# A change to a kernel

A Trainium2 kernel in raw Bass. Each change is traced through the code before it is run; then its result is given, and at the end why.

## The inputs

From the reference program:

~~~python
D_MODEL = 1024
BATCH = 1
SEQ = 512
DEPTH = 2
GRID_W = 64
CTX_LEN = 256
NORM_EPS = 1e-6
ROPE_BASE = 10000.0
N_MOD = 6
MLA_HEADS = 8
MLA_Q_LORA = 384
MLA_KV_LORA = 256
MLA_NOPE = 64
MLA_ROPE = 32
MLA_V = 64
MLA_WIDTH = MLA_HEADS * MLA_V
MLA_SCALE = (MLA_NOPE + MLA_ROPE) ** -0.5
ATTN_Q_BLOCK = 128
POOL_WINDOWS = (2, 4, 8, 16)
POOL_GROUPS = 4
POOL_GROUP_DIM = 128
POOL_WIDTH = POOL_GROUPS * POOL_GROUP_DIM
SWA_Q_HEADS = 8
SWA_KV_HEADS = 2
SWA_HEAD_DIM = 64
SWA_WINDOW = 128
SWA_BLOCK = 128
SWA_WIDTH = SWA_Q_HEADS * SWA_HEAD_DIM
SWA_SCALE = SWA_HEAD_DIM ** -0.5
N_BRANCHES = 3
IN_SPLITS = (MLA_Q_LORA, MLA_KV_LORA, MLA_ROPE, POOL_WIDTH, SWA_Q_HEADS * SWA_HEAD_DIM, SWA_KV_HEADS * SWA_HEAD_DIM, SWA_KV_HEADS * SWA_HEAD_DIM, N_BRANCHES * D_MODEL)
IN_OFFSETS = tuple(sum(IN_SPLITS[:j]) for j in range(len(IN_SPLITS) + 1))
IN_WIDTH = IN_OFFSETS[-1]
N_EXPERTS = 64
TOP_K = 8
N_GROUPS = 8
TOPK_GROUPS = 4
D_EXPERT = 256
D_SHARED = 256
~~~

## The kernel

This version passes the check below. Parts that the changes do not touch are left out, as marked.

~~~python
from contextlib import ExitStack
import concourse.bass as bass
from concourse import mybir
F32, F32R, BF16, I32 = mybir.dt.float32, mybir.dt.float32r, mybir.dt.bfloat16, mybir.dt.int32
ALU, ACT, AX = mybir.AluOpType, mybir.ActivationFunctionType, mybir.AxisListType
P = 128
D, DEPTH, SEQ, CTX = 1024, 2, 512, 256
DK = D // P
TOK = CTX + SEQ
NT, CT = TOK // P, CTX // P
EPS = 1e-6
QL, KVL, ROPE, POOLW, SWQ, SWKV = 384, 256, 32, 512, 512, 128
OFF_CQ, OFF_CKV, OFF_U, OFF_QS, OFF_KS, OFF_G = 0, 384, 672, 1184, 1696, 1952
HEADS, NOPE, VD, HD = 8, 64, 64, 64
# ... lines 15 to 18 left out
E, DE, TOPK, GROUPS, KEEP = 64, 256, 8, 8, 4
ROUTED = 2.5
NEG = -1e30
UW = 800
UC, UL = 8, 8 + CTX + 16
# ... lines 24 to 38 stand in the diff
MASK, MASK2 = 640, 512
def active(l):
    return list(range(NT)) if l < DEPTH - 1 else list(range(CT, NT))
def max_blocks(l):
    return (len(active(l)) * P * TOPK + E * (P - 1)) // P
# ... lines 44 to 47 left out
        self.kind, self.args, self.drain, self.slot, self.fill, self.count = kind, args, drain, slot, fill, count
def make_plan():
    jobs, names, panels = [], {}, []
    counts = {"act": 0, "dve": 0}
    def add(kind, *args, drain=None, panel=None):
        if drain is None:
            jobs.append(Job(kind, args, None, None, None, None))
            return
        counts[drain] += 1
        n = counts["act"] + counts["dve"]
        job = Job(kind, args, drain, (n - 1) % 3, n, counts[drain])
        jobs.append(job)
        names[(kind,) + args] = job
        for p in (panel if isinstance(panel, list) else [panel] if panel else []):
            if not panels or all(q[0] != p for q in panels):
                panels.append([p, job])
            for q in panels:
                if q[0] == p:
                    q[1] = job
    def modulation(l, p, *between):
        add("modr", l, p, drain="act", panel=("mod", l, p))
        for kind, args, kw in between:
# ... lines 70 to 102 left out
    for l in range(DEPTH):
        A = active(l)
# ... lines 105 to 150 left out
        for which in ("gt1", "A2", "B2"):
            for s in streams:
                add("bc", l, which, s, drain="act")
        for i, t in enumerate(A):
            add("o", l, t, drain="dve", panel=[("wo", l, 0), ("wo", l, 1)])
            if i:
                add("f", l, A[i - 1], drain="act")
        for s in streams:
            add("bc", l, "gt2", s, drain="act")
        add("f", l, A[-1], drain="act")
# ... lines 161 to 174 stand in the diff
        add("moe", l)
# ... lines 176 to 184 stand in the diff
    with ExitStack() as stack:
        def sb(name, n, dt=F32, rows=P):
            return stack.enter_context(nc.sbuf_tensor(name, [rows, n], dt))
        def sem(name):
            return stack.enter_context(nc.semaphore(name))
# ... lines 190 to 195 left out
        HT = region("region_h", 6144)
        Q = region("region_q", 6144)
        K = region("region_k", 6144)
        VY = region("region_v", 6144)
        C = region("region_c", 4608)
        ring = region("ring", RING * SLOT)
        con = sb("con", NCONST)
        masks = sb("masks", MASK + MASK2, BF16)
        def cst(name, rows=P):
            a, b = CONSTS[name]
            return con[0:rows, a:b]
        ident = cst("ident")
# ... lines 208 to 210 left out
        vecT = sb("vecT", DEPTH * NVEC)
        modT = sb("modT", DEPTH * 96)
        AB = sb("AB", DEPTH * 32)
# ... lines 214 to 230 stand in the diff
        den, rden = sb("den", 16), sb("rden", 16)
        def split_view(name, n):
            return nc.alloc_sbuf_tensor_at(f"{name}_split", [P, n], F32R, offset=start[name])[:]
# ... lines 234 to 281 left out
        BC["gt2", 0], BC["gt2", 1] = BC["gt1", 0], BC["gt1", 1]
        fb = C[:, 0:2048].rearrange("p (a n) -> p a n", a=2)
        junk = C[:, 2048:3072]
# ... lines 285 to 307 stand in the diff
        filled = sem("filled")
        drained = {"act": sem("drained_act"), "dve": sem("drained_dve")}
        s_x, s_xs, s_xr = sem("s_x"), sem("s_xs"), sem("s_xr")
        s_csm, s_css = sem("s_csm"), sem("s_css")
        ssq_ready, var_ready, rstd_ready, xn_ready = sem("ssq_ready"), sem("var_ready"), sem("rstd_ready"), sem("xn_ready")
        pre_ssq, pre_var, pre_rstd, summed = sem("pre_ssq"), sem("pre_var"), sem("pre_rstd"), sem("summed")
        rms_rec, rms_sqrt, cn_ready = sem("rms_rec"), sem("rms_sqrt"), sem("cn_ready")
# ... lines 315 to 322 left out
        w_ready, s_w = sem("w_ready"), [sem("s_w0"), sem("s_w1")]
        sh_silu, sh_ready, s_sh = sem("sh_silu"), sem("sh_ready"), [sem("s_sh0"), sem("s_sh1")]
        setup_dve, s_zero, tab_ready = sem("setup_dve"), sem("s_zero"), sem("tab_ready")
        s_turns = sem("s_turns")
        cT_zero = sem("cT_zero")
        s_row, s_hz, s_acc1, sink_neg = sem("s_row"), sem("s_hz"), sem("s_acc1"), sem("sink_neg")
# ... lines 329 to 338 stand in the diff
            ins.then_inc(chain[e][0], 1)
            eng.wait_ge(chain[e][0], chain[e][1])
        def after(eng, *name):
            j = names[name]
            eng.wait_ge(drained[j.drain], j.count)
        def full(l, kind):
            return l < DEPTH - 1 or kind in ("ckv", "kr", "ks")
        def pview(ps, everything, rows=P):
# ... lines 347 to 364 left out
        def column(l, which, s, k):
            if which in ("A1", "A2"):
                at = l * 32 + (16 if which == "A2" else 0) + 2 * k + s
                return AB[:, at:at + 1]
            at = l * 96 + 2 * (8 * {"sh1": 0, "gt1": 2, "B2": 3, "gt2": 5}[which] + k) + s
            return modT[:, at:at + 1]
# ... lines 371 to 384 left out
        def split_piece(l, i):
            if i < 4:
                key, at = ("ks", l), 512 * i
            else:
                key, at = (("qs", l), 512 * (i - 4)) if i < 12 else (("u", l), 512 * (i - 12))
# ... lines 390 to 415 left out
        block = stack.enter_context(nc.Block())
        def loop_end(eng):
            eng.drain().then_inc(loops_done, 1)
# ... lines 419 to 424 stand in the diff
                at = 0
                for v in (b_mod, g_mix, g_ffn, pool_scale, g_mla_q, g_mla_kv):
                    rows = v.shape[1] // P
                    sp.dma_start(layer_vecs[l][at:at + rows, :], v[l].rearrange("(k p) -> k p", p=P)).then_inc(s_vecs[l], 16)
# ... lines 429 to 472 left out
            def load_panel(n):
                key, _ = panels[n]
# ... lines 475 to 486 left out
            for l in range(1, DEPTH):
                load_vectors(l)
# ... lines 489 to 494 stand in the diff
                load_until(("qs", l))
                sp.wait_ge(filled, names["yT", l, "m", NT - 1].fill)
                sp.dma_start(cs_s, rope_swa).then_inc(s_css, 16)
                load_until(("wo", l, 1))
                sp.wait_ge(filled, names["b", l, 3, 2, 1].fill)
                if l == 0:
                    sp.dma_start(XT[:, 0:CT, :], ctx[0].rearrange("(t p) d -> p t d", p=P)).then_inc(s_xr, 16)
                    sp.dma_start(XT[:, CT:NT, :], x[0].rearrange("(t p) d -> p t d", p=P)).then_inc(s_xr, 16)
                else:
# ... lines 504 to 510 stand in the diff
                    for g, w in enumerate((w_exp_gate, w_exp_up)):
                        sp.dma_start(wgu[s][:, g, :, :].rearrange("p k n -> p (k n)"),
                                     w[l][bass.ds(e, 1), :, :].rearrange("e (p k) n -> (e p) (k n)", p=P))\
                            .then_inc(sl[f"wgu{s}"], 16)
                def load_down(e, s):
                    sp.dma_start(wdn[s].rearrange("p c n -> p (c n)"),
                                 w_exp_down[l][bass.ds(e, 1), :, :].rearrange("e (p c) n -> (e p) (c n)", p=P))\
                        .then_inc(sl[f"wdn{s}"], 16)
                def expert(n):
                    return sp.value_load(tab[0:1, bass.ds(n, 1)], min_val=0, max_val=E - 1)
# ... lines 521 to 538 stand in the diff
                    sp.dma_start(BC["A2", 0], g_final.partition_broadcast(P)).then_inc(s_gfin, 16)
                for i, t in enumerate(A):
                    for a in range(2):
                        sp.dma_start(comb[i][:, a, :], ACC[a][t * P:t * P + P, :]).then_inc(s_comb[i], 16)
# ... lines 543 to 552 left out
        def _(pe):
            mm = nc.tensor.matmul
            def panel(key):
# ... lines 556 to 574 left out
            def weights2(l, what, col, n):
# ... lines 576 to 578 left out
                for k in range(DK):
                    _, at, high = split_piece(l, i0 + k // per)
# ... lines 581 to 583 left out
            def turn(ps, tiles):
                for at, t in tiles:
# ... lines 586 to 645 stand in the diff
            pe.wait_ge(s_con, 16)
            fills = []
            for job in jobs:
# ... lines 649 to 681 left out
                elif kind in ("cq", "ckv", "kr"):
                    l = a[0]
                    col, width, key = {"cq": (0, 384, "cq"), "ckv": (0, 288, "ckv"), "kr": (256, 288, "ckv")}[kind]
                    col += P * a[1] if len(a) > 1 else 0
                    w = chunks(panel((key, l)), DK, width)
                    rows = ROPE if kind == "kr" else P
# ... lines 688 to 881 left out
                elif kind == "tab":
                    after(pe, "end", a[0])
                    mm(ps[0:1, 0:TABN], onesb[0:E, 0:1], Gb[0:E, :], start=True, stop=True)
                    mm(ps[0:1, 128:128 + TABN], nbb[0:E, 0:1], Gb[0:E, :], start=True, stop=True)
                    last = mm(ps[0:1, 256:257], nbb[0:E, 0:1], onesb[0:E, 0:1], start=True, stop=True)
# ... lines 887 to 896 stand in the diff
        def _(act):
            A_ = nc.scalar.activation
# ... lines 899 to 902 left out
            def moe(l):
                sl = L[l]
                act.wait_ge(tab_ready, l + 1)
                n_blocks = act.value_load(tab[0:1, 2 * TABN:2 * TABN + 1], min_val=1, max_val=max_blocks(l))
                def tokens(s, count):
                    act.wait_ge(sl["tr_done"], count)
                    copy(xgT[:, s, 0:4, :], m_tr[:, 0:512].rearrange("p (k s) -> p k s", k=4)).then_inc(sl["xgT_a"], 1)
                def silu(s, count):
                    act.wait_ge(sl["gu_done"], count)
                    A_(s1[:, s, :], m_gu[s][:, 0:DE], ACT.Silu).then_inc(sl["silu_done"], 1)
                act.sem_inc(sl["y_a"], 1)
                tokens(0, 1)
                silu(0, 1)
                tokens(1, 2)
                with act.Fori(0, max_turns(l) // UNROLL) as m:
                    with act.If(UNROLL * m < n_blocks):
                        for r in range(UNROLL):
# ... lines 920 to 925 stand in the diff
                                act.wait_ge(sl[f"scat{1 - s}"], 16 * (UNROLL // 2 * m + r // 2 + 1))
                                copy(yb[:, 1 - s, 0:512], m_y[:, 0:512]).then_inc(sl["y_a"], 1)
            def weights_high(l, i):
                at = loaded(act, gate_key(l, i))
                if i == 0:
                    act.wait_ge(filled, names["yT", l, "s", NT - 1].fill)
# ... lines 932 to 936 left out
            for job in jobs:
# ... lines 938 to 1111 left out
                for i in split_now(kind, a) if kind != "qsp" else ():
                    key, at, high = split_piece(l, i)
# ... lines 1114 to 1120 left out
        def _(dve):
            vec = nc.vector
            tt, ts, stt = vec.tensor_tensor, vec.tensor_scalar, vec.scalar_tensor_tensor
            def link(ins):
                step("dve", dve, ins)
# ... lines 1126 to 1144 left out
            def route(l, t):
# ... lines 1146 to 1174 left out
                link(tt(t3, sc, t2, ALU.mult))
                link(vec.tensor_reduce(total, t3, AX.X, ALU.add))
                link(vec.reciprocal(inv, total))
# ... lines 1178 to 1248 stand in the diff
                    t = A[i]
                    if l < DEPTH - 1:
                        dve.wait_ge(pre_ssq, NT * l + i + 1)
                        inv_mean(ssq[:, t:t + 1], ssq[:, t:t + 1], D).then_inc(pre_var, 1)
# ... lines 1253 to 1259 left out
                for i, t in enumerate(A):
# ... lines 1261 to 1263 left out
                    tt(XT[:, t, :], XT[:, t, :], a[:, 0, :], ALU.add).then_inc(combined, 1)
                    if i:
                        finish(i - 1)
                finish(len(A) - 1)
            vec.memset(cT[:], 0.0).then_inc(cT_zero, 1)
# ... lines 1269 to 1275 stand in the diff
                mine = job.drain == "dve"
                l = a[0] if a else 0
                last = None
                if kind == "mod" and a == (0, 0):
                    dve.wait_ge(ssq_ready, norm_no(l, 0))
                    inv_mean(ssq[:, 0:NT], ssq[:, 0:NT], D).then_inc(var_ready, 1)
# ... lines 1282 to 1382 left out
                elif kind == "PV" and a[2] % HEADS == HEADS - 1:
                    _, br, i = a
# ... lines 1385 to 1400 left out
                elif kind == "b":
                    _, n2, b, cc = a
# ... lines 1403 to 1417 left out
                elif kind == "o":
# ... lines 1419 to 1430 left out
                    inv_mean(ssq[:, t:t + 1], ssq[:, t:t + 1], D).then_inc(var_ready, 1)
                    dve.wait_ge(rstd_ready, norm_no(l, n + 1))
                    if n >= 2:
                        after(dve, "f", l, active(l)[n - 2])
                        dve.wait_ge(s_h[n % 2], store_no(l, n) - 16)
                    fr = fb[:, n % 2, :]
# ... lines 1437 to 1455 stand in the diff
                    link(vec.tensor_reduce(endc[0:E, 8:9], endc[0:E, 1:1 + MAXB], AX.X, ALU.add))
                    last = vec.tensor_copy(nbb[0:E, 0:1], endc[0:E, 8:9])
                elif kind == "end":
                    link(vec.tensor_copy(endc[0:E, 9:10], ps[0:E, 0:1]))
                    last = ts(Gb[0:E, :], cst("iotan", E), endc[0:E, 9:10], None, ALU.is_ge)
# ... lines 1461 to 1467 stand in the diff
                    last = None
# ... lines 1469 to 1479 stand in the diff
                    dve.sem_inc(drained["dve"], 1)
                if kind == "T" and a[1] == "m" and a[2] in HALF:
                    k = HALF.index(a[2])
                    dve.wait_ge(h_high, DK * l + k + 1)
                    tt(h_lo[:, k, :], hT[:, k, :], h_hi[:, k, :], ALU.subtract).then_inc(h_low, 1)
                for i in split_now("S" if kind == "T" else kind, a) if kind in ("T", "qsp") else ():
                    _, at, high = split_piece(l, i)
# ... lines 1487 to 1489 left out
        def _(pool):
            gp = nc.gpsimd
            turns = s_turns
            def link(ins):
                step("pool", pool, ins)
# ... lines 1495 to 1509 left out
            for l in range(DEPTH):
# ... lines 1511 to 1515 left out
                for g in range(4):
# ... lines 1517 to 1528 left out
                    for start, n in ((UL, SEQ), (UC, CTX))[:2 if l < DEPTH - 1 else 1]:
                        for side in range(2):
                            v = w[:, start + side * (n - 8):start + side * (n - 8) + 8]
                            ins = gp.tensor_tensor(v, v, edge[:, side, :], ALU.mult)
                        link(ins)
                    for start, n in ((UL, SEQ), (UC, CTX))[:2 if l < DEPTH - 1 else 1]:
                        ins = gp.tensor_tensor(u[:, start:start + n], w[:, start:start + n], u[:, start:start + n], ALU.subtract)
                    ins.then_inc(pooled, 1)
                    pool.wait_ge(pooled, 4 * l + g + 1)
                for n, t in enumerate(A):
# ... lines 1539 to 1592 stand in the diff
                    a = comb[i]
                    pool.wait_ge(s_comb[i], 32 * (l + 1))
                    gp.tensor_tensor(a[:, 0, :], a[:, 0, :], a[:, 1, :], ALU.add).then_inc(summed, 1)
def constants():
    import numpy as np
    con = np.zeros((P, NCONST), np.float32)
    def put(name, v):
        a, b = CONSTS[name]
        con[:, a:b] = v
    i = np.arange(P)
    put("ident", np.eye(P))
    put("ones", 1.0)
# ... lines 1605 to 1616 stand in the diff
        for j in range(8):
            edges[g, 0, j] = w / (j + w // 2 - max(j - w // 2, 0))
# ... lines 1619 to 1625 stand in the diff
    def rope(dim):
        n = dim // 4
        t = np.arange(SEQ)
        inv = np.float32(10000.0) ** (-np.arange(n, dtype=np.float32) / np.float32(n))
        table = np.zeros((P, 2, SEQ), np.float32)
        for p in range(P):
            part, f = p % dim // n, p % n
            pos = (t // 64 if part < 2 else t % 64).astype(np.float32)
            ang = pos * inv[f]
# ... lines 1635 to 1641 stand in the diff
def kernel(**inputs):
    import numpy as np
    import concourse.bacc as bacc
# ... lines 1645 to 1655 left out
~~~

## The check

Each version is built for the chip and then run in the instruction-level simulator with its race detector on. The run must end, and the outputs must be finite and agree with the reference within bounds. A version can fail by a data race, a semaphore race, a deadlock, NaN or inf, wrong values, a read of memory that it has not written, or a refusal by the build. The simulator fills memory that was never written with NaN and refuses most reads of bytes that still belong to an earlier tile.

## Change 1, to the kernel above

~~~diff
--- before.py
+++ after.py
@@ -24,15 +24,16 @@
 MAXB = TOK // P
 TABN = 120
 UNROLL = 4
+DEPTH_W = 4
+LISTN = E * MAXB
 HROW = D + E
 RING, SLOT = 3, 4096
 NVEC = 73
 V_B, V_GM, V_GF, V_PS, V_GQ, V_GKV = 0, 48, 56, 64, 68, 71
 CONSTS = {}
 _at = 0
-for _name, _n in (("ident", 128), ("ones", 128), ("perm16", 128), ("perm8", 128), ("tri", 128), ("tokid", 3 * NT), ("sel2", 2),
-                  ("thr", MAXB), ("iotan", TABN), ("dummy", 1), ("negdummy", 1), ("edges", 64), ("lower", 64),
-                  ("slot1", TOK)):
+for _name, _n in (("ident", 128), ("ones", 128), ("perm16", 128), ("perm8", 128), ("tri", 128), ("sel2", 2),
+                  ("thr", MAXB), ("iotan", TABN), ("edges", 64), ("lower", 64), ("listbase", E)):
     CONSTS[_name] = (_at, _at + _n)
     _at += _n
 NCONST = _at
@@ -161,14 +162,14 @@
         for t in A:
             add("r", l, t, drain="act", panel=("router", l))
         for i, t in enumerate(A):
-            if i == len(A) - 1:
-                for u in A:
-                    add("pos", l, u, drain="dve")
+            add("sg", l, t, drain="dve", panel=("shgu", l))
+            if i < len(A) - 1:
+                add("pos", l, t, drain="dve")
+            if i == len(A) - 2:
+                add("pos", l, A[-1], drain="dve")
                 add("cnt", l, drain="dve")
                 add("end", l, drain="dve")
                 add("tab", l, drain="dve")
-                add("first", l)
-            add("sg", l, t, drain="dve", panel=("shgu", l))
             for u in A[i - 1:i] + (A[-1:] if i == len(A) - 1 else []):
                 add("sT", l, u, drain="act")
                 add("sd", l, u, drain="act", panel=("shd", l))
@@ -176,9 +177,11 @@
     return jobs, names, panels
 def build(nc, x, c, ctx, c_ctx, w_mod, b_mod, g_mix, g_ffn, w_in, g_mla_q, g_mla_kv, w_mla_uq, w_mla_ukv, w_pool,
           pool_scale, swa_sink, w_br_mla, w_br_pool, w_br_swa, w_out, w_router, router_bias, w_exp_gate, w_exp_up,
-          w_exp_down, w_sh_gate, w_sh_up, w_sh_down, g_final, consts, mask, rope_mla, rope_swa, out):
+          w_exp_down, w_sh_gate, w_sh_up, w_sh_down, g_final, consts, mask, rope_mla, rope_swa,
+          choice, nobody, out):
     H = nc.dram_tensor("h_rows", [TOK + P, HROW], F32, kind="Internal").ap()
     ACC = [nc.dram_tensor(f"acc{i}", [TOK + P, D], F32, kind="Internal").ap() for i in range(2)]
+    LISTS = [nc.dram_tensor(f"slot_list{l}", [P * LISTN, 1], I32, kind="Internal").ap() for l in range(DEPTH)]
     XS = nc.dram_tensor("x_saved", [TOK, D], F32, kind="Internal").ap()
     jobs, names, panels = make_plan()
     panel_no = {p[0]: n for n, p in enumerate(panels)}
@@ -214,17 +217,19 @@
         ssq, rstd = sb("ssq", 8), sb("rstd", 8)
         zero = sb("zero", 256)
         scores = sb("scores", NT * E)
-        posm = sb("posm", NT * E)
+        key = sb("key", 3 * E)
+        over = sb("over", E * (MAXB - 1))
+        best = sb("best", 8)
+        place = sb("place", NT * 8, I32)
+        choices = sb("choices", NT * 8, I32)
         rt = sb("rt", 6 * E)
         rsm = sb("rsm", 64)
         Mb = sb("Mb", NT * E, BF16)
-        onesb, trib, tokb = sb("onesb", P, BF16), sb("trib", P, BF16), sb("tokb", 3 * NT, BF16)
+        onesb, trib = sb("onesb", P, BF16), sb("trib", P, BF16)
         nbb, Gb = sb("nbb", 2, BF16), sb("Gb", TABN, BF16)
         endc = sb("endc", 16)
         tab = sb("tab", 2 * TABN + 8, I32, 1)
-        idx = sb("idx", 4, I32)
-        idxf = sb("idxf", 2)
-        pcol = sb("pcol", 3)
+        idx_in, idx_out = sb("idx_in", 4, I32), sb("idx_out", 2, I32)
         bias = sb("bias", DEPTH * E)
         sink = sb("sink", 2 * DEPTH * HEADS)
         mx, nb = sb("mx", 4), sb("nb", 32)
@@ -285,23 +290,23 @@
         otmp = C[:, 3072:4096]
         Wt = rt[:, 4 * E:6 * E].rearrange("p (a n) -> p a n", a=2)
         tabf = rt[0:1, 0:2 * TABN + 8]
-        xg = C[:, 0:2 * HROW].rearrange("p (a n) -> p a n", a=2)
+        xg = [w[:, HROW * i:HROW * i + HROW] for w in (C, HT) for i in range(2)]
         s1 = C[:, 2176:2688].rearrange("p (a n) -> p a n", a=2)
         hb = C[:, 2688:3200].rearrange("p (a n) -> p a n", a=2)
         hTb = C[:, 3200:3712].rearrange("p (a n) -> p a n", a=2)
-        oh = C[:, 3712:4480].bitcast(BF16).rearrange("p (a t s) -> p a t s", a=2, t=NT)
+        slots = C[:, 3712:3712 + LISTN].bitcast(I32)
         xgT = Q[:, 0:2048].rearrange("p (a k s) -> p a k s", a=2, k=DK)
         yb = Q[:, 2048:4096].rearrange("p (a n) -> p a n", a=2)
-        WSL = [K, VY]
+        WSL = [K, VY, ring[:, 0:6144], ring[:, 6144:12288]]
         wgu = [w[:, 0:4096].rearrange("p (g k n) -> p g k n", g=2, k=DK) for w in WSL]
         wdn = [w[:, 4096:6144].rearrange("p (c n) -> p c n", c=2) for w in WSL]
-        comb = [w[:, 2048 * i:2048 * i + 2048].rearrange("p (a n) -> p a n", a=2) for w in WSL for i in range(3)]
+        comb = [w[:, 2048 * i:2048 * i + 2048].rearrange("p (a n) -> p a n", a=2) for w in WSL[0:2] for i in range(3)]
         PS = stack.enter_context(nc.psum_tensor("ps", [P, 4096], F32))
         slot = [PS[:, 1024 * i:1024 * i + 1024] for i in range(3)]
         OB = [PS[:, 3072:3584], PS[:, 3584:4096]]
         m_gu = [PS[:, 0:512], PS[:, 512:1024]]
         m_tr, m_y = PS[:, 1024:2048], PS[:, 2048:3072]
-        m_h, m_i = PS[:, 3072:3328], PS[:, 3584:3587]
+        m_h = PS[:, 3072:3328]
         s_con, s_vec, s_mask = sem("s_con"), sem("s_vec"), sem("s_mask")
         s_vecs = [sem(f"s_vecs{l}") for l in range(DEPTH)]
         s_panel = [sem(f"s_panel{i}") for i in range(RING)]
@@ -329,10 +334,12 @@
         s_comb, combined, s_out = [sem(f"s_comb{i}") for i in range(NT)], sem("combined"), sem("s_out")
         s_gfin, fin_ready = sem("s_gfin"), sem("fin_ready")
         loops_done, layer_done = sem("loops_done"), sem("layer_done")
-        L = [{n: sem(f"{n}_{l}") for n in ("wgu0", "wgu1", "wdn0", "wdn1", "gu_done", "tr_done", "hT_done", "idx_done",
-                                             "dn_done", "silu_done", "h_ready", "xgT_a", "xgT_b", "hT_ev", "idx_ready",
-                                             "oh_ready", "y_a", "y_b", "gat0", "gat1", "scat0", "scat1", "idx_copied", "idx_low")}
+        L = [{n: sem(f"{n}_{l}") for n in ("wgu0", "wgu1", "wgu2", "wgu3", "wdn0", "wdn1", "wdn2", "wdn3",
+                                             "gu_done", "tr_done", "hT_done", "dn_done", "silu_done", "h_ready",
+                                             "xgT_a", "xgT_b", "hT_ev", "y_a", "y_b", "gat0", "gat1", "gat2", "gat3",
+                                             "scat0", "scat1", "listed", "list_in", "slots_ready", "in_ready", "out_ready")}
              for l in range(DEPTH)]
+        s_choice, s_empty, placed = sem("s_choice"), sem("s_empty"), sem("placed")
         chain = {e: [sem(f"chain_{e}"), 0] for e in ("act", "dve", "pool")}
         def step(e, eng, ins):
             chain[e][1] += 1
@@ -419,6 +426,7 @@
         @block.sync
         def _(sp):
             sp.dma_start(con[:], consts).then_inc(s_con, 16)
+            sp.dma_start(choices[:], choice).then_inc(s_choice, 16)
             sp.dma_start(vecs[0:8, :], c.rearrange("a (k p) -> (a k) p", p=P)).then_inc(s_vec, 16)
             sp.dma_start(vecs[8:16, :], c_ctx.rearrange("(k p) -> k p", p=P)).then_inc(s_vec, 16)
             def load_vectors(l):
@@ -489,6 +497,8 @@
             load_until(("mod", 0, 3))
             sp.dma_start(mask_in, mask).then_inc(s_mask, 16)
             for l in range(DEPTH):
+                sp.dma_start(LISTS[l].rearrange("(p n) a -> p (n a)", p=P), nobody).then_inc(s_empty, 16)
+            for l in range(DEPTH):
                 A = active(l)
                 sp.dma_start(cs_m, rope_mla).then_inc(s_csm, 16)
                 load_until(("uq", l))
@@ -504,7 +514,12 @@
                     sp.dma_start(XT[:, CT:NT, :], XS[CTX:TOK, :].rearrange("(t p) d -> p t d", p=P)).then_inc(s_xr, 16)
                 load_until(("shd", l))
                 sl = L[l]
+                def store_shared(n):
+                    after(sp, "sd", l, A[n])
+                    sp.dma_start(ACC[0][A[n] * P:A[n] * P + P, :], yb[:, n % 2, :]).then_inc(s_sh[n % 2], 16)
                 sp.wait_ge(filled, names["o", l, A[-1]].fill)
+                for n in range(len(A) - 2):
+                    store_shared(n)
                 sp.wait_ge(tab_ready, l + 1)
                 n_blocks = sp.value_load(tab[0:1, 2 * TABN:2 * TABN + 1], min_val=1, max_val=max_blocks(l))
                 def load_gate_up(e, s):
@@ -521,18 +536,24 @@
                 for n in range(2):
                     load_gate_up(expert(n), n)
                     load_down(expert(n), n)
-                sp.wait_ge(sl["gu_done"], 1)
-                load_gate_up(expert(2), 0)
+                sp.wait_ge(sl["listed"], 16 * TOPK * len(A))
+                sp.dma_start(slots, LISTS[l].rearrange("(p n) a -> p (n a)", p=P)).then_inc(sl["list_in"], 16)
+                for n in (len(A) - 2, len(A) - 1):
+                    store_shared(n)
+                sp.wait_ge(filled, names["sd", l, A[-1]].fill)
+                for n in range(2, DEPTH_W):
+                    load_gate_up(expert(n), n)
+                    load_down(expert(n), n)
                 with sp.Fori(0, max_turns(l) // UNROLL) as m:
                     with sp.If(UNROLL * m < n_blocks):
                         for r in range(UNROLL):
-                            n, s = UNROLL * m + r + 1, (r + 1) % 2
-                            with sp.If(n + 2 < n_blocks):
+                            n = UNROLL * m + r
+                            with sp.If(n + DEPTH_W < n_blocks):
+                                e = expert(n + DEPTH_W)
                                 sp.wait_ge(sl["gu_done"], n + 1)
-                                load_gate_up(expert(n + 2), s)
-                            with sp.If(n + 1 < n_blocks):
-                                sp.wait_ge(sl["dn_done"], n)
-                                load_down(expert(n + 1), 1 - s)
+                                load_gate_up(e, r)
+                                sp.wait_ge(sl["dn_done"], n + 1)
+                                load_down(e, r)
                 loop_end(sp)
                 sp.wait_ge(loops_done, 5 * (l + 1))
                 if l == DEPTH - 1:
@@ -586,60 +607,47 @@
                     last = nc.tensor.transpose(ps[0:t.shape[1], at:at + t.shape[0]], t, ident[0:t.shape[0], 0:t.shape[0]])
                 return last
             tiles_done = [0]
-            def moe(l, part):
+            def moe(l):
                 sl = L[l]
                 pe.wait_ge(tab_ready, l + 1)
                 n_blocks = pe.value_load(tab[0:1, 2 * TABN:2 * TABN + 1], min_val=1, max_val=max_blocks(l))
-                A = active(l)
-                def slots_of(n, count):
-                    pe.wait_ge(sl["oh_ready"], count)
-                    for i, t in enumerate(A):
-                        last = mm(m_i, oh[:, n % 2, t, :], tokb[:, 3 * t:3 * t + 3], start=i == 0, stop=i == len(A) - 1)
-                    last.then_inc(sl["idx_done"], 1)
                 def turn_tokens(s, gathered):
                     pe.wait_ge(sl[f"gat{s}"], gathered)
-                    v = xg[:, s, 0:D].rearrange("s (p k) -> s k p", k=DK)
+                    v = xg[s][:, 0:D].rearrange("s (p k) -> s k p", k=DK)
                     turn(m_tr, [(k * P, v[:, k, :]) for k in range(DK)]).then_inc(sl["tr_done"], 1)
-                def gate_up(s, turns, n):
-                    pe.wait_ge(sl[f"wgu{s}"], 32 * turns)
+                def gate_up(w, turns, n):
+                    s = w % 2
+                    pe.wait_ge(sl[f"wgu{w}"], 32 * turns)
                     pe.wait_ge(sl["xgT_a"], n + 1)
                     pe.wait_ge(sl["xgT_b"], n + 1)
                     for k in range(DK):
-                        last = mm(m_gu[s], xgT[:, s, k, :], wgu[s][:, :, k, :], start=k == 0, stop=k == DK - 1)
+                        last = mm(m_gu[s], xgT[:, s, k, :], wgu[w][:, :, k, :], start=k == 0, stop=k == DK - 1)
                     last.then_inc(sl["gu_done"], 1)
                 def turn_hidden(s, n):
                     pe.wait_ge(sl["h_ready"], n + 1)
                     hv = hb[:, s, :].rearrange("s (p c) -> s c p", c=2)
                     turn(m_h, [(cc * P, hv[:, cc, :]) for cc in range(2)]).then_inc(sl["hT_done"], 1)
-                if part == "first":
-                    slots_of(0, 1)
-                    pe.wait_ge(sl["idx_ready"], 1)
-                    slots_of(1, 2)
-                    return
                 turn_tokens(0, 16)
                 gate_up(0, 1, 0)
                 turn_tokens(1, 16)
-                slots_of(2, 3)
                 turn_hidden(0, 0)
                 with pe.Fori(0, max_turns(l) // UNROLL) as m:
                     with pe.If(UNROLL * m < n_blocks):
                         for r in range(UNROLL):
-                            n, s = UNROLL * m + r + 1, (r + 1) % 2
-                            half = UNROLL // 2 * m
+                            n, s, w, before = UNROLL * m + r + 1, (r + 1) % 2, (r + 1) % UNROLL, r
                             with pe.If(n < n_blocks):
-                                gate_up(s, half + (r + 1) // 2 + 1, n)
-                                turn_tokens(1 - s, 16 * (half + (r + 2) // 2 + 1))
-                                pe.wait_ge(sl["idx_ready"], n + 2)
-                                slots_of(r + 1, n + 3)
+                                gate_up(w, m + (r + 1) // UNROLL + 1, n)
+                            with pe.If(n + 1 < n_blocks):
+                                turn_tokens((r + 2) % UNROLL, 16 * (m + (r + 2) // UNROLL + 1))
                             with pe.If(n <= n_blocks):
-                                pe.wait_ge(sl[f"wdn{1 - s}"], 16 * (half + r // 2 + 1))
+                                pe.wait_ge(sl[f"wdn{before}"], 16 * (m + 1))
                                 pe.wait_ge(sl["hT_ev"], n)
                                 pe.wait_ge(sl["y_a"], n)
                                 pe.wait_ge(sl["y_b"], n)
                                 for side in range(2):
                                     for cc in range(2):
                                         last = mm(m_y[:, 512 * side:512 * side + 512], hTb[:, 1 - s, cc * P:cc * P + P],
-                                                  wdn[1 - s][:, cc, 512 * side:512 * side + 512], start=cc == 0, stop=cc == 1)
+                                                  wdn[before][:, cc, 512 * side:512 * side + 512], start=cc == 0, stop=cc == 1)
                                 last.then_inc(sl["dn_done"], 1)
                             with pe.If(n < n_blocks):
                                 turn_hidden(s, n)
@@ -887,10 +895,8 @@
                 elif kind == "moe":
                     for before in fills[-3:]:
                         pe.wait_ge(drained[before.drain], before.count)
-                    moe(a[0], "turns")
+                    moe(a[0])
                     loop_end(pe)
-                elif kind == "first":
-                    moe(a[0], "first")
                 if job.drain:
                     last.then_inc(filled, 1)
         @block.scalar
@@ -920,6 +926,7 @@
                             n, s = UNROLL * m + r + 1, (r + 1) % 2
                             with act.If(n < n_blocks):
                                 silu(s, n + 1)
+                            with act.If(n + 1 < n_blocks):
                                 tokens(1 - s, n + 2)
                             with act.If(n <= n_blocks):
                                 act.wait_ge(sl["dn_done"], n)
@@ -1178,71 +1185,56 @@
                 if n >= 2:
                     dve.wait_ge(s_w[n % 2], store_no(l, n) - 16)
                 ts(Wt[:, n % 2, :], t3, inv, ROUTED, ALU.mult, ALU.mult).then_inc(w_ready, 1)
-            def moe(l, part):
+            def place_tokens(l, t, ps):
+                M, (base, u, b) = Mb[:, t * E:t * E + E], (key[:, i * E:i * E + E] for i in range(3))
+                n = active(l).index(t)
+                a, _ = CONSTS["thr"]
+                levels = con[:, a + 1:a + MAXB].unsqueeze(1).broadcast_to([P, E, MAXB - 1])
+                past = over[:].rearrange("p (e k) -> p e k", e=E)
+                stt(base, ps[:, 0:E], float(LISTN), cst("listbase"), ALU.mult, ALU.add)
+                link(tt(past, ps[:, 0:E].unsqueeze(2).broadcast_to([P, E, MAXB - 1]), levels, ALU.is_gt))
+                vec.tensor_reduce(b, past, AX.X, ALU.add).then_inc(drained["dve"], 1)
+                dve.wait_ge(drained["dve"], names["pos", l, t].count)
+                link(stt(u, b, 1.0 - P * LISTN, base, ALU.mult, ALU.add))
+                link(tt(u, u, M, ALU.mult))
+                link(vec.max(best[:], u))
+                ts(place[:, 8 * n:8 * n + 8], best[:], -1.0, None, ALU.add).then_inc(placed, 1)
+            def moe(l):
                 sl = L[l]
-                A = active(l)
-                a0 = A[0]
                 n_blocks = dve.value_load(tab[0:1, 2 * TABN:2 * TABN + 1], min_val=1, max_val=max_blocks(l))
-                def one_hot(n, s):
-                    e = dve.value_load(tab[0:1, bass.ds(n, 1)], min_val=0, max_val=E - 1)
-                    b = dve.value_load(tab[0:1, bass.ds(n + TABN, 1)], min_val=0, max_val=MAXB - 1)
-                    a, _ = CONSTS["slot1"]
-                    slots = con[:, bass.ds(a + b * P, P)].unsqueeze(1).broadcast_to([P, len(A), P])
-                    rows = posm[:, a0 * E:NT * E].rearrange("p (t e) -> p t e", e=E)[:, :, bass.ds(e, 1)]
-                    tt(oh[:, s, a0:NT, :], slots, rows.broadcast_to([P, len(A), P]), ALU.is_equal)\
-                        .then_inc(sl["oh_ready"], 1)
-                    return e
-                def take_index(count, i4):
-                    dve.wait_ge(sl["idx_done"], count)
-                    vec.tensor_copy(pcol[:], m_i).then_inc(sl["idx_copied"], 1)
-                    dve.wait_ge(sl["idx_copied"], count)
-                    stt(idxf[:, 0:1], pcol[:, 2:3], cst("negdummy"), pcol[:, 0:1], ALU.mult, ALU.add)\
-                        .then_inc(sl["idx_low"], 1)
-                    dve.wait_ge(sl["idx_low"], count)
-                    stt(idx[:, i4:i4 + 1], idxf[:, 0:1], cst("dummy"), pcol[:, 1:2], ALU.add, ALU.add)\
-                        .then_inc(sl["idx_ready"], 1)
                 def tokens(s, count):
                     dve.wait_ge(sl["tr_done"], count)
                     vec.tensor_copy(xgT[:, s, 4:8, :], m_tr[:, 512:1024].rearrange("p (k s) -> p k s", k=4))\
                         .then_inc(sl["xgT_b"], 1)
-                def hidden(s, n):
+                def hidden(s, w, n):
                     e = dve.value_load(tab[0:1, bass.ds(n, 1)], min_val=0, max_val=E - 1)
                     dve.wait_ge(sl["silu_done"], n + 1)
-                    stt(hb[:, s, :], s1[:, s, :], xg[:, s, bass.ds(e + D, 1)], m_gu[s][:, DE:2 * DE],
+                    stt(hb[:, s, :], s1[:, s, :], xg[w][:, bass.ds(e + D, 1)], m_gu[s][:, DE:2 * DE],
                         ALU.mult, ALU.mult).then_inc(sl["h_ready"], 1)
                 def turned_hidden(s, n):
                     dve.wait_ge(sl["hT_done"], n + 1)
                     vec.tensor_copy(hTb[:, s, :], m_h).then_inc(sl["hT_ev"], 1)
-                if part == "first":
-                    one_hot(0, 0)
-                    one_hot(1, 1)
-                    take_index(1, 0)
-                    take_index(2, 1)
-                    one_hot(2, 0)
-                    return
+                dve.wait_ge(sl["list_in"], 16)
+                ts(slots, slots, 3, None, ALU.logical_shift_right).then_inc(sl["slots_ready"], 1)
                 dve.sem_inc(sl["y_b"], 1)
                 tokens(0, 1)
-                hidden(0, 0)
+                hidden(0, 0, 0)
                 tokens(1, 2)
-                take_index(3, 2)
                 turned_hidden(0, 0)
-                one_hot(3, 1)
                 with dve.Fori(0, max_turns(l) // UNROLL) as m:
                     with dve.If(UNROLL * m < n_blocks):
                         for r in range(UNROLL):
                             n, s = UNROLL * m + r + 1, (r + 1) % 2
                             with dve.If(n < n_blocks):
-                                hidden(s, n)
+                                hidden(s, (r + 1) % UNROLL, n)
+                            with dve.If(n + 1 < n_blocks):
                                 tokens(1 - s, n + 2)
-                                dve.wait_ge(sl[f"scat{s}"], 16 * (UNROLL // 2 * m + (r + 1) // 2 + 1))
-                                take_index(n + 3, (r + 3) % 4)
                             with dve.If(n <= n_blocks):
                                 dve.wait_ge(sl["dn_done"], n)
                                 dve.wait_ge(sl[f"scat{1 - s}"], 16 * (UNROLL // 2 * m + r // 2 + 1))
                                 vec.tensor_copy(yb[:, 1 - s, 512:1024], m_y[:, 512:1024]).then_inc(sl["y_b"], 1)
                             with dve.If(n < n_blocks):
                                 turned_hidden(s, n)
-                                one_hot(n + 3, 1 - s)
             def combine(l):
                 A = active(l)
                 def finish(i):
@@ -1269,7 +1261,6 @@
             dve.wait_ge(s_con, 16)
             vec.tensor_copy(onesb[:], cst("ones"))
             vec.tensor_copy(trib[:], cst("tri"))
-            vec.tensor_copy(tokb[:], cst("tokid"))
             vec.memset(zero[:], 0.0).then_inc(s_zero, 1)
             for job in jobs:
                 kind, a, ps = job.kind, job.args, slot[job.slot] if job.drain else None
@@ -1437,19 +1428,17 @@
                     link(stt(fr, XT[:, t, :], rstd[:, t:t + 1], BC["A2", s], ALU.mult, ALU.mult))
                     tt(fr, fr, BC["B2", s], ALU.add).then_inc(f_ready, 1)
                 elif kind == "r":
-                    if a[1] < NT - 2:
+                    if active(l).index(a[1]) < 2:
                         route(l, a[1])
                 elif kind == "sg":
                     n = active(l).index(a[1])
                     dve.wait_ge(sh_silu, n + 1 + (NT if l else 0))
                     last = tt(hb[:, n % 2, :], s1[:, n % 2, :], ps[:, DE:2 * DE], ALU.mult)
-                    last.then_inc(drained["dve"], 1)
-                    last = None
-                    if n < 2:
-                        route(l, NT - 2 + n)
                 elif kind == "pos":
-                    t = a[1]
-                    last = tt(posm[:, t * E:t * E + E], ps[:, 0:E], Mb[:, t * E:t * E + E], ALU.mult)
+                    place_tokens(l, a[1], ps)
+                    n = active(l).index(a[1])
+                    if n + 2 < len(active(l)):
+                        route(l, active(l)[n + 2])
                 elif kind == "cnt":
                     link(vec.tensor_copy(endc[0:E, 0:1], ps[0:E, 0:1]))
                     link(ts(endc[0:E, 1:1 + MAXB], cst("thr", E), endc[0:E, 0:1], None, ALU.is_lt))
@@ -1461,7 +1450,8 @@
                 elif kind == "tab":
                     ts(tabf[0:1, 0:TABN], ps[0:1, 0:TABN], float(E - 1), None, ALU.min)
                     link(tt(tabf[0:1, TABN:2 * TABN], cst("iotan", 1), ps[0:1, 128:128 + TABN], ALU.subtract))
-                    ts(tabf[0:1, TABN:2 * TABN], tabf[0:1, TABN:2 * TABN], float(MAXB - 1), None, ALU.min)
+                    link(ts(tabf[0:1, TABN:2 * TABN], tabf[0:1, TABN:2 * TABN], float(MAXB - 1), None, ALU.min))
+                    stt(tabf[0:1, TABN:2 * TABN], tabf[0:1, 0:TABN], float(MAXB), tabf[0:1, TABN:2 * TABN], ALU.mult, ALU.add)
                     link(vec.tensor_copy(tabf[0:1, 2 * TABN:2 * TABN + 1], ps[0:1, 256:257]))
                     last = vec.tensor_copy(tab[0:1, 0:2 * TABN + 1], tabf[0:1, 0:2 * TABN + 1])
                     last.then_inc(drained["dve"], 1)
@@ -1469,11 +1459,9 @@
                     dve.wait_ge(drained["dve"], job.count)
                     dve.sem_inc(tab_ready, 1)
                 elif kind == "moe":
-                    moe(l, "turns")
+                    moe(l)
                     loop_end(dve)
                     combine(l)
-                elif kind == "first":
-                    moe(l, "first")
                 if last is not None:
                     last.then_inc(drained["dve"], 1)
                 elif kind in ("krp", "qrp", "qsp", "ksp"):
@@ -1539,54 +1527,63 @@
                     pool.wait_ge(f_ready, n + 1 + (NT if l else 0))
                     pool.dma_start(H[t * P:t * P + P, 0:D], fb[:, n % 2, :]).then_inc(s_h[n % 2], 16)
                     pool.dma_start(ACC[1][t * P:t * P + P, :].rearrange("p (a n) -> p a n", a=4), zr).then_inc(s_acc1, 16)
+                pool.wait_ge(s_choice, 16)
+                pool.wait_ge(s_empty, 16 * DEPTH)
                 for n, t in enumerate(A):
                     pool.wait_ge(w_ready, n + 1 + (NT if l else 0))
                     pool.dma_start(H[t * P:t * P + P, D:HROW], Wt[:, n % 2, :]).then_inc(s_w[n % 2], 16)
-                for n, t in enumerate(A[:-2]):
-                    after(pool, "sd", l, t)
-                    pool.dma_start(ACC[0][t * P:t * P + P, :], yb[:, n % 2, :]).then_inc(s_sh[n % 2], 16)
+                    pool.wait_ge(placed, n + 1 + (NT if l else 0))
+                    for j in range(TOPK):
+                        at = bass.IndirectOffsetOnAxis(ap=place[:, 8 * n + j:8 * n + j + 1], axis=0)
+                        pool.indirect_dma_start(LISTS[l], at, choices[:, 8 * t + j:8 * t + j + 1], None)\
+                            .then_inc(sl["listed"], 16)
                 for s in range(2):
                     for q in (s_h, s_w):
                         pool.wait_ge(q[s], store_no(l, len(A) - 2 + s))
-                def gather(s, i4, count):
-                    pool.wait_ge(sl["idx_ready"], count)
+                pool.wait_ge(tab_ready, l + 1)
+                n_blocks = pool.value_load(tab[0:1, 2 * TABN:2 * TABN + 1], min_val=1, max_val=max_blocks(l))
+                def column(n):
+                    return pool.value_load(tab[0:1, bass.ds(n + TABN, 1)], min_val=0, max_val=LISTN - 1)
+                def gather(w, n, free=None):
+                    at = column(n)
+                    if free is not None:
+                        pool.wait_ge(sl["h_ready"], free)
+                    gp.tensor_copy(idx_in[:, w:w + 1], slots[:, bass.ds(at, 1)]).then_inc(sl["in_ready"], 1)
+                    pool.wait_ge(sl["in_ready"], n + 1)
                     pool.sem_inc(turns, 1)
-                    pool.indirect_dma_start(xg[:, s, :], None, H, bass.IndirectOffsetOnAxis(ap=idx[:, i4:i4 + 1], axis=0),
-                                           bounds_check=TOK - 1, oob_is_err=False).then_inc(sl[f"gat{s}"], 16)
-                def add_block(s, i4, k, before):
+                    pool.indirect_dma_start(xg[w], None, H, bass.IndirectOffsetOnAxis(ap=idx_in[:, w:w + 1], axis=0),
+                                            bounds_check=TOK - 1, oob_is_err=False).then_inc(sl[f"gat{w}"], 16)
+                def add_block(s, k, before):
+                    at = column(k)
+                    pool.wait_ge(sl[f"scat{s}"], 16 * (before + 1))
+                    gp.tensor_copy(idx_out[:, s:s + 1], slots[:, bass.ds(at, 1)]).then_inc(sl["out_ready"], 1)
+                    pool.wait_ge(sl["out_ready"], k + 1)
                     pool.wait_ge(sl["y_a"], k + 2)
                     pool.wait_ge(sl["y_b"], k + 2)
-                    pool.wait_ge(sl[f"scat{s}"], 16 * (before + 1))
                     pool.sem_inc(turns, 1)
-                    pool.indirect_dma_start(ACC[s], bass.IndirectOffsetOnAxis(ap=idx[:, i4:i4 + 1], axis=0),
+                    pool.indirect_dma_start(ACC[s], bass.IndirectOffsetOnAxis(ap=idx_out[:, s:s + 1], axis=0),
                                             yb[:, s, :], None, compute_op=ALU.add).then_inc(sl[f"scat{s}"], 16)
-                for s in range(2):
-                    gather(s, s, s + 1)
-                for n in (len(A) - 2, len(A) - 1):
-                    after(pool, "sd", l, A[n])
-                    pool.dma_start(ACC[0][A[n] * P:A[n] * P + P, :], yb[:, n % 2, :]).then_inc(s_sh[n % 2], 16)
+                pool.wait_ge(sl["slots_ready"], 1)
+                for w in range(2):
+                    gather(w, w)
+                pool.wait_ge(filled, names["sd", l, A[-1]].fill)
+                for w in range(2, UNROLL):
+                    gather(w, w)
                 for s in range(2):
                     pool.wait_ge(s_sh[s], store_no(l, len(A) - 2 + s))
                 pool.wait_ge(s_acc1, 16 * (NT + (len(A) if l else 0)))
                 for s in range(2):
                     pool.dma_start(ACC[s][TOK:TOK + P, :].rearrange("p (a n) -> p a n", a=4), zr).then_inc(sl[f"scat{s}"], 16)
-                pool.wait_ge(tab_ready, l + 1)
-                n_blocks = pool.value_load(tab[0:1, 2 * TABN:2 * TABN + 1], min_val=1, max_val=max_blocks(l))
-                pool.wait_ge(sl["h_ready"], 1)
-                gather(0, 2, 3)
                 with pool.Fori(0, max_turns(l) // UNROLL) as m:
                     with pool.If(UNROLL * m < n_blocks):
                         for r in range(UNROLL):
                             n, s = UNROLL * m + r + 1, (r + 1) % 2
-                            with pool.If(n < n_blocks):
-                                pool.wait_ge(sl["h_ready"], n + 1)
-                                gather(s, (r + 3) % 4, n + 3)
+                            with pool.If(n + 3 < n_blocks):
+                                gather(r, n + 3, n)
                             with pool.If(n <= n_blocks):
-                                add_block(1 - s, r, n - 1, UNROLL // 2 * m + r // 2)
+                                add_block(1 - s, n - 1, UNROLL // 2 * m + r // 2)
                 pool.wait_ge(sl["scat0"], 16 * ((n_blocks + 1) // 2) + 16)
                 pool.wait_ge(sl["scat1"], 16 * (n_blocks // 2) + 16)
-                pool.wait_ge(sl["gat0"], 16 * ((n_blocks + 1) // 2) + 16)
-                pool.wait_ge(sl["gat1"], 16 * (n_blocks // 2) + 16)
                 pool.sem_inc(turns, 1)
                 loop_end(pool)
                 for i, t in enumerate(A):
@@ -1605,12 +1602,9 @@
     put("perm16", (i[:, None] ^ 16) == i[None, :])
     put("perm8", (i[:, None] ^ 8) == i[None, :])
     put("tri", i[:, None] <= i[None, :])
-    put("tokid", np.stack([np.stack([i, np.full(P, P * t), np.ones(P)], 1) for t in range(NT)], 1).reshape(P, -1))
     put("thr", P * np.arange(MAXB))
     put("sel2", i[:, None] % 32 == np.arange(2)[None, :])
     put("iotan", np.arange(TABN))
-    put("dummy", (TOK + i)[:, None])
-    put("negdummy", -(TOK + i)[:, None])
     edges = np.ones((4, 2, 8))
     for g in range(4):
         w = 2 << g
@@ -1619,7 +1613,10 @@
             edges[g, 1, j] = w / (min(w // 2, 8 - j) + w // 2)
     put("edges", edges.reshape(1, -1))
     put("lower", (np.arange(8)[None, :] < np.arange(8)[:, None]).reshape(1, -1))
-    put("slot1", 1 + np.arange(TOK))
+    put("listbase", MAXB * np.arange(E) - LISTN + 1)
+    token = P * np.arange(NT)[None, :, None] + i[:, None, None]
+    choice = (TOPK * token + np.arange(TOPK)).reshape(P, NT * TOPK).astype(np.int32)
+    nobody = np.broadcast_to((TOPK * (TOK + i)).astype(np.int32)[:, None], (P, LISTN))
     prev = np.where(i[None, :] >= i[:, None], 0.0, -NEG)
     nxt = np.where(i[None, :] <= i[:, None], 0.0, -NEG)
     mask = np.concatenate([prev, np.zeros((P, P)), nxt, np.zeros((P, CTX)), prev, np.zeros((P, 3 * P))], 1)
@@ -1635,7 +1632,8 @@
             table[p, 0] = np.cos(ang)
             table[p, 1] = np.sin(ang) * (-1 if part % 2 == 0 else 1)
         return table
-    return {"consts": con, "mask": mask.astype(np.float32), "rope_mla": rope(ROPE), "rope_swa": rope(HD)}
+    return {"consts": con, "mask": mask.astype(np.float32), "rope_mla": rope(ROPE), "rope_swa": rope(HD),
+            "choice": choice, "nobody": nobody}
 _INS = ['x', 'c', 'ctx', 'c_ctx', 'w_mod', 'b_mod', 'g_mix', 'g_ffn', 'w_in', 'g_mla_q', 'g_mla_kv', 'w_mla_uq',
         'w_mla_ukv', 'w_pool', 'pool_scale', 'swa_sink', 'w_br_mla', 'w_br_pool', 'w_br_swa', 'w_out', 'w_router',
         'router_bias', 'w_exp_gate', 'w_exp_up', 'w_exp_down', 'w_sh_gate', 'w_sh_up', 'w_sh_down', 'g_final']
~~~

### Trace

1. The hunks, in order.
 - Constants: `tokid`, `dummy`, `negdummy`, `slot1` leave and `listbase` enters; LISTN = 64*6 = 384.
 - Job plan: `pos` is interleaved with `sg`, and `first` goes.
 - DRAM: `LISTS`, `choice`, `nobody`.
 - SBUF: `key`, `over`, `best`, `place`, `choices`, `idx_in`, `idx_out`; `posm`, `tokb`, `idx`, `idxf`, `pcol` go.
 - Views: four `xg` (C and HT), four weight slots (K, VY, two in `ring`), `slots` in C. `m_i` goes.
 - Semaphores: per-layer set changed, plus `s_choice`, `s_empty`, `placed`.
 - SP: list fills, list read-back, shared stores, four-deep weight loads.
 - PE, ACT, DVE, Pool: turn loops reindexed; the one-hot matmul is replaced by scattered lists.
 - Host tables: `listbase`, `choice`, `nobody`.

2. Space. Removed SBUF words are 384 (`posm`), 9 (`tokb`), 9 (`idx`, `idxf`, `pcol`) and 788 of constants. Added are 192+320+8+48+48+6 and 64 of constants. The total shrinks. `ring` has 3*4096 = 12288 words, so `ring[:, 6144:12288]` fits. `slots` ends at 4096 of C's 4608, and `xg` ends at 2176, where `s1` begins. Semaphores grow by 6 per layer and 3 more, 15 in all. The full list is left out, so this total cannot be formed.

3. Is the place arithmetic right? With 1-based rank q in expert e, `base` = 384q + 6e - 384 + 1 = 384(q-1)+6e+1. `past` counts thresholds 128..640 below q, so b = (q-1)//128. `u` = b(1-49152)+base = 384((q-1)%128)+6e+b+1. Masking by M zeroes the others, `vec.max` takes the eight nonzero values, and -1 gives partition*384 + 6e + b. For q=129, e=2: b=1, u=14, place 13, that is partition 0, column 13, as wanted. The largest intermediate is about 295,000, exact below 2^24. `(p n) a -> p (n a)` reads it back in that shape.

4. Does the choice slot j matter? The value 8*token+j is shifted right by 3, leaving token; `nobody` gives TOK+p. The Trainium skill's page on DVE scalar operands says logical shifts are exact on raw bits. Duplicate destinations would lose a writer, but each (q,e) is unique, so no index repeats.

5. Table. The column is min(n - start, 5) + 6*e, at most 383 = LISTN-1, within `column`'s bound. The extra `link` makes the clamp complete before the `stt`, and the following link covers the `stt` before the copy.

6. `place_tokens` hazards. `base` and `past` each read one PSUM operand, legal on VectorE. `tensor_reduce` reads only `over`, and its increment on `drained["dve"]` follows both PSUM reads, the tensor `tt` being linked. The wait at this job's count covers `b`. `last` stays None, so there is no second increment. `best` is linked before `ts`. In the printed DVE code `key` is not rebound; the left-out DVE lines cannot be checked.

7. Can route and pos deadlock? Routes 0 and 1 run at `r`; pos n routes n+2. Route 2 waits for Pool's store of Wt 0. Pool does store 0, waits `placed` 1, which pos 0 gives before calling route 2, then scatters. Route 3 waits store 1, reached after `placed` 1. It closes. PE's `pos` branch, however, is in lines left out: a wait there for its own tile's mask works, one for all tiles' masks would stop. The lines are unprinted and no guess is made.

8. PSUM and scratch reuse after reordering. Jobs go sg0,pos0,sg1,pos1,sT0,sd0,sg2. sg2's slot needs job pos1 drained, hence sg0 has read `s1[0]`. sg2 fills after sT0, so `hb[0]` is free. Near the end sg5 follows tab,sT3,sd3, and its slot needs tab drained, hence sg3. No gap.

9. List traffic. Pool waits `s_empty` 32 before the first scatter. Each tile issues eight scatters on `listed`; SP waits 16*8*len(A), the full total (768 or 512), so no partial count is trusted. Are the unordered scatters a race? Their addresses are disjoint by step 3 and each `place` column is read only. A detector that took each scatter as covering all of `LISTS[l]` would object; nothing printed shows such behaviour. SP then fills `slots`, DVE waits `list_in`, shifts, and signals `slots_ready`. Earlier `otmp` uses are behind `placed` in DVE order.

10. SP order. It stores shared tiles 0..len-3, with sd(len-3) placed after `tab` in the plan, then waits `tab_ready`. The last two stores come after `listed`. sd(len-1) reuses the `yb` half of len-3, already stored, so it needs none of the delayed stores. `listed` needs only placed tiles, all before the last sg. No cycle.

11. Ring and HT reuse. Weights 2 and 3 load after `names["sd", l, A[-1]].fill`, after the last PE use of panels. The panels behind this layer's `shd` come after SP waits `loops_done`. `gather(2)` and `gather(3)` wait for the same fill, so PE has finished with HT. Rows skipped by `bounds_check` keep old bytes: C[0:2048] held `fb`, the tail held `junk`. HT's exact layout is in unprinted lines, so that its first 2176 columns are written is likely rather than shown. Padding rows scatter to TOK+p, outside the result.

12. Weight loop by hand. m=0, r=0: SP n=0 loads block 4 into slot 0 after `gu_done` 1 and `dn_done` 1. PE at r=3 calls `gate_up(0, 2, 4)`, waiting 64 on `wgu0`: two loads of 32. At m=5, r=1: block 22 in slot 2, waiting 32*6; its loads are blocks 2,6,..,22, six. Down for block 21 uses slot 1 and waits 16*6. The last down, n = n_blocks, runs under `n <= n_blocks`. SP's wait `dn_done` n+1 needs no weights past block n+1's, loaded already. No cycle.

13. Token loop. `turn_tokens((r+2)%4, 16*(m+(r+2)//4+1))` at r=2,m=0 takes block 4, slot 0, count 32. Pool issued it at r=0 with `gather(0, 4, 1)`, after `h_ready` 1, when block 0's weights column has been read. `in_ready` counts 5 for block 4. The `n+1 < n_blocks` guard matches on PE, ACT, DVE, and a Pool gather is issued for exactly the same blocks. At least 4096 routed rows give at least 32 blocks, so four prologue gathers are all consumed; removing the final `gat` waits leaves none unobserved.

14. Evacuation. PE turns block n+1 after `gate_up(n)` waited `xgT_a` and `xgT_b` at n+1, so `m_tr` is free. `m_gu[s]` is rewritten after `turn_hidden(n-2)` waited `h_ready`. ACT reads bank 2 and DVE bank 3 of `m_tr`. DVE reads `m_gu` only after `silu_done`. Banks do not collide.

15. Scatter loop. `add_block(1-s, n-1, 2m + r//2)`: for k=5 (m=1,r=1), before=2, wait 48 = zero fill plus blocks 1 and 3. `idx_out` is copied after that wait, so no DMA in flight still reads it. `out_ready` waits k+1 = 6. Pool's copy is followed by its semaphore wait before its consumer. ACC stores precede it through `s_sh` and `s_acc1`.

16. Host inputs. `choice` and `nobody` are int32 while the older tables are float32. The skill's DMA page ties casts to GpSimd. How `kernel` declares these tensors is left out, so a refusal there is possible but unshown.

17. Weighing. No printed line yields a fault. The riskiest new access is the gather into `xg[2]` and `xg[3]` over HT, closed by `pool.wait_ge(filled, names["sd", l, A[-1]].fill)`. Remaining doubts are PE's unseen `pos` wait, the detector's view of the list scatters, and the dtype declaration. The forecast is a pass.

Verdict before the run: it passes the check (chance of passing: 69 in 100).

### Result

The version passed the check. It also gave the right result on a Trainium2 chip.

## Why change 1 passed

A near version failed with a data race:

~~~text
RaceCondition: Single-core race (core 0)
READ(idx_in) without proper synchronization with prior op WRITE(idx_in) which is Pool instruction #145, but this READ is only synchronized with Pool instructions through #143.
Prior Instruction I-14720 :  PL TensorCopy out=[dt.int32@idx_in_set:[[4, 128], [1, 1]]] in=[dt.int32@region_c_set:R[Pool_tmp_14725][[4608, 128], [1, 1]]]  update:S[chain_pool]++1
[cut]
~~~

From that version to this one:

~~~diff
--- before.py
+++ after.py
@@ -338,5 +338,5 @@
                                              "gu_done", "tr_done", "hT_done", "dn_done", "silu_done", "h_ready",
                                              "xgT_a", "xgT_b", "hT_ev", "y_a", "y_b", "gat0", "gat1", "gat2", "gat3",
-                                             "scat0", "scat1", "listed", "list_in", "slots_ready")}
+                                             "scat0", "scat1", "listed", "list_in", "slots_ready", "in_ready", "out_ready")}
              for l in range(DEPTH)]
         s_choice, s_empty, placed = sem("s_choice"), sem("s_empty"), sem("placed")
@@ -1549,5 +1549,6 @@
                     if free is not None:
                         pool.wait_ge(sl["h_ready"], free)
-                    link(gp.tensor_copy(idx_in[:, w:w + 1], slots[:, bass.ds(at, 1)]))
+                    gp.tensor_copy(idx_in[:, w:w + 1], slots[:, bass.ds(at, 1)]).then_inc(sl["in_ready"], 1)
+                    pool.wait_ge(sl["in_ready"], n + 1)
                     pool.sem_inc(turns, 1)
                     pool.indirect_dma_start(xg[w], None, H, bass.IndirectOffsetOnAxis(ap=idx_in[:, w:w + 1], axis=0),
@@ -1556,5 +1557,6 @@
                     at = column(k)
                     pool.wait_ge(sl[f"scat{s}"], 16 * (before + 1))
-                    link(gp.tensor_copy(idx_out[:, s:s + 1], slots[:, bass.ds(at, 1)]))
+                    gp.tensor_copy(idx_out[:, s:s + 1], slots[:, bass.ds(at, 1)]).then_inc(sl["out_ready"], 1)
+                    pool.wait_ge(sl["out_ready"], k + 1)
                     pool.wait_ge(sl["y_a"], k + 2)
                     pool.wait_ge(sl["y_b"], k + 2)
~~~

The copy into `idx_in` and the indirect DMA that reads it stand in a runtime loop. The near version joined them with `link`. `step` runs `chain[e][1] += 1` while the program is built, then waits on that fixed number, but inside `pool.Fori` the same instructions repeat and `chain_pool` keeps rising. From the second trip the wait is already met, so it orders nothing.

The message fits. The write is a Pool `TensorCopy` into `idx_in` from `region_c` at a register offset, updating `chain_pool`, and its reader is synchronized only through #143, not #145. The reader is not named; it is likely the gather's `indirect_dma_start`. The trip is not named either.

Here `pool.wait_ge(sl["in_ready"], n + 1)` uses the runtime block number. The prologue waits for 1 to 4, and `gather(r, n + 3, n)` waits for 4m+r+5. Every block below `n_blocks` is gathered once, so each copy has its own target. `out_ready` likewise waits for `k + 1` = 4m+r+1. Both semaphores are per layer, so they start from zero.

The deciding rule comes from the code of `step` and the message. The GPSIMD page adds that consecutive Pool instructions do not order the cores. Whether the near version reads a stale index on the chip is not shown.

The trace in hindsight. The forecast was right. Steps 13 and 15 decided it: `in_ready` reaches 5 for block 4, `out_ready` 6 for k = 5, and step 15 names the wait between copy and consumer. Neither says why a fixed build-time count would fail in the loop, and step 17 ranked the HT gather as riskiest instead. 

Step 7 (PE's `pos` wait), step 9 (`otmp` uses), step 11 (HT's earlier contents) and step 16 (input dtypes) rested on left-out lines. The pass settles the doubts about the `pos` wait, the detector's view of the list scatters and the int32 inputs for the build and simulator; the correct chip result supports them there.

To carry over. When a compute instruction and its dependent DMA move into a runtime loop and a wait on a semaphore that keeps rising joins them, check that the wait takes its target from a runtime value such as the loop's index, since a count kept in Python while building is already met from the second trip.
